# A change to a kernel

A Trainium2 kernel in raw Bass. Each change is traced through the code before it is run; then its result is given, and at the end why.

## The inputs

From the reference program:

~~~python
D_MODEL = 1024
BATCH = 1
SEQ = 512
DEPTH = 1
DEC_BATCH = 8
DEC_SEQ = 8
PAST_LEN = 4096
PAGE_SIZE = 128
EPS = 1e-6
D_FF = ((8 * D_MODEL // 3 + 127) // 128) * 128
GLA_WIDTH = D_MODEL // 2
GLA_HEADS = 4
GLA_DV = GLA_WIDTH // GLA_HEADS
GLA_DK = GLA_DV // 2
GLA_QK_WIDTH = GLA_HEADS * GLA_DK
GLA_GATE_RANK = 16
GLA_TAU = 16.0
GLA_CHUNK = 16
S5_WIDTH = D_MODEL - GLA_WIDTH
S5_P = 16
S5_GROUPS = S5_WIDTH // S5_P
S5_N = 64
S5_DT_MIN = 0.001
S5_DT_MAX = 0.1
MIX_WIDTH = GLA_WIDTH + S5_WIDTH
CROSS_HEADS = 4
CROSS_DH = D_MODEL // CROSS_HEADS
MEM_LEN = 256
IN_SIZES = (GLA_QK_WIDTH, GLA_QK_WIDTH, GLA_WIDTH, GLA_GATE_RANK, GLA_WIDTH, S5_WIDTH)
IN_WIDTH = sum(IN_SIZES)
SPLIT_POINTS = tuple(int(s) for s in np.cumsum(IN_SIZES)[:-1])
kernel_name = "hymba_gla_s5_macaron_decode_step"
~~~

The reference program's inputs, by name, type and shape:

~~~text
x_prompt: float32 [1, 512, 1024]
x_sample: float32 [8, 8, 1024]
state_gla: float32 [1, 8, 4, 64, 128]
state_s5_re: float32 [1, 8, 32, 64]
state_s5_im: float32 [1, 8, 32, 64]
cache_mem_k: float32 [1, 8, 256, 4, 256]
cache_mem_v: float32 [1, 8, 256, 4, 256]
mem_prompt: float32 [1, 256, 1024]
g_ffn1: float32 [1, 1024]
w_ffn1_gu: float32 [1, 1024, 5632]
w_ffn1_down: float32 [1, 2816, 1024]
g_mix: float32 [1, 1024]
w_in: float32 [1, 1024, 2064]
w_gla_gate: float32 [1, 16, 256]
b_gla_gate: float32 [1, 256]
g_gla_out: float32 [1, 128]
s5_lambda_re: float32 [1, 32, 64]
s5_lambda_im: float32 [1, 32, 64]
s5_log_dt: float32 [1, 32]
s5_b_re: float32 [1, 32, 64, 16]
s5_b_im: float32 [1, 32, 64, 16]
s5_c_re: float32 [1, 32, 16, 64]
s5_c_im: float32 [1, 32, 16, 64]
s5_d: float32 [1, 32, 16]
s5_w_glu: float32 [1, 32, 16, 16]
s5_b_glu: float32 [1, 32, 16]
w_out: float32 [1, 1024, 1024]
g_cross: float32 [1, 1024]
g_mem: float32 [1, 1024]
w_cq: float32 [1, 1024, 1024]
w_ckv: float32 [1, 1024, 2048]
w_co: float32 [1, 1024, 1024]
g_ffn2: float32 [1, 1024]
w_ffn2_gu: float32 [1, 1024, 5632]
w_ffn2_down: float32 [1, 2816, 1024]
g_final: float32 [1024]
~~~

## The kernel

This version passes the check below. Parts that the changes do not touch are left out, as marked.

~~~python
import math
from contextlib import ExitStack
import concourse.bass as bass
from concourse import mybir
F32 = mybir.dt.float32
F32R = mybir.dt.float32r
I32 = mybir.dt.int32
ALU = mybir.AluOpType
ACT = mybir.ActivationFunctionType
AX = mybir.AxisListType.X
P = 128
D = 1024
KD = D // P
TP, NB, BT = 512, 8, 8
TS = NB * BT
T = TP + TS
TH = T // 2
# ... lines 18 to 42 left out
def hymba_kernel(nc, A, O, consts):
    with ExitStack() as ctx:
        def sb(name, shape, dt=F32):
            return ctx.enter_context(nc.sbuf_tensor(name, shape, dt))
# ... lines 47 to 76 left out
        R = sb("R", [P, T])
        gua = sb("gua", [P, 3, T])
        gs, us, act = (gua[:, i, :] for i in range(3))
# ... lines 80 to 94 left out
        PS = ctx.enter_context(nc.psum_tensor("PS", [P, 8, 512], F32))
        def bank(b, *dims, at=0, rows=P):
# ... lines 97 to 99 left out
            v = PS[0:rows, :, :].rearrange("p b n -> p (b n)")[:, b * 512 + at:b * 512 + at + n]
# ... lines 101 to 107 left out
        KS = PR[:, 6:8, :]
        TOT = {1: zb, 2: gs.rearrange("p (f n) -> p f n", f=2), 4: view(MM, 10384, 2, T // 4), 8: view(MM, 8896, 2, T // 8),
               16: view(MM, 10672, 2, TP // 16), 32: view(MM, 9040, 2, TP // 32), 64: view(MM, 10736, 2, NCH)}
        vtok = view(MM, 4608, NT, H * DV)
        zg = gs[:]
        zt = sq[:]
        wgate = view(MM, 8896, H * DK)
        GATE_ROWS = (0, 32, 64, 112)
        bgate = view(MM, 9152, 2)
        ggla = view(MM, 9154, 1)
        wzg = view(MM, 9168, KD, RANK)
        Sall = view(Xs, 0, 2, NCH + 1, DV)
        S0 = view(Xs, 2304, 2, NB, DV)
        o_tok = view(Xs, 4352, 18, DV)
        ktok = view(Xs, 6912, NT, 2 * P)
        kem = view(Xs, 8192, NB, 2, DK)
        QM = view(MM, 9168, 2, NB, TS)
        SCp = view(MM, 7168, H, 4, CH)
        SCs = view(MM, 8192, 2, CH)
        osq = view(Hs, 4608, 18, DV)
        oss, oms, oroot, otmp = (view(MM, 10304 + 20 * i, 18) for i in range(4))
        og = view(AR, 4 * T, H, T)
        CA = view(MM, 0, G, L5 + 1, P5)
        tc = view(MM, 4608, G, C5P)
        sg = view(MM, 6656, G, C5P)
        sm = view(MM, 9296, 15, G)
        x0 = view(MM, 9776, NB, G)
        s1 = view(MM, 10032, NB, G)
        bglu = view(MM, 10288, 4)
        Win = view(Hs, 0, G, P)
        TT = view(Hs, 4096, G, P)
        bU, bV, BV, Bb = (view(AR, 512 * i, G, P5) for i in range(4))
        cU, cV = (view(AR, 2048 + 512 * i, G, P5) for i in range(2))
        pr, pi = (view(AR, 3072 + 288 * i, G, L5 + 1) for i in range(2))
        prr, pir = (view(AR, 3648 + 256 * i, G, L5) for i in range(2))
        x0s = view(AR, 4160, NB, G)
        dd = AR[0:P5, 4416:4416 + G]
        prep = AR[:, 4448:5120]
        WT = view(AR, 5120, G, L5, P5)
        Kt = AR[0:P5, 5120:9216].rearrange("p (g j) -> p g j", g=G)
        ktmp = AR[0:P5, 0:G * P5].rearrange("p (g q) -> p g q", g=G)
        nat = view(MM, 5120, 4, P)
        nat2 = view(MM, 5632, 4, P)
        gnat = nat2[0:6 * KD, 2, :]
        x0n = view(MM, 6144, 2, P)
        x0sn = view(MM, 6400, 2, P)
        u2 = view(AR, 0, G, C5)
        UT = AR[0:C5, 8 * T:8 * T + 4096].rearrange("p (g s q) -> p g s q", g=G, s=L5)
        zin = view(Hs, 0, G, C5P)
        zz = view(Hs, 2048, G, C5P)
        dw_buf = [view(Hs, 8192 + 512 * i, 448) for i in range(2)]
        Y2 = Hs[0:C5, 0:4096].rearrange("p (t j) -> p t j", t=L5)
        XS = view(AR, 12 * T, G, C5)
        keep5 = view(AR, 12 * T, G, C5P)
        wglu = view(Hs, 8704, 4, P)
        zT = view(Hs, 4608, 4, T)
        sig, sog = (view(MM, 1280, T), us), (gs, act)
        s1o = view(MM, 8448, 3, P)
        Snew = view(AR, 4 * T, 2, NB, DV)
        KVT = view(MM, 0, 16, M)
        KVN = view(MM, 4096, 2, 2 * D)
        mh = view(ARr, 8 * T, KD, M)
        ml = view(ARr, 0, KD, M)
        mnat = view(MM, 2048, 2, D)
        msq = view(MM, 0, D)
        mdiag = view(MM, 1024, 2, P)
        qT = PR[:, 0:8, :]
        PT = view(AR, 8 * T, H, 2, TP)
        KB = [view(Hs, 2048 * i, 2, D) for i in range(4)]
        KB += [view(Xs, 4096, 2, D), view(Xs, 6144, 2, D), KB[0], KB[1]]
        VB = [KB[2], KB[3], KB[4], KB[5], view(MM, 0, 2, D), view(MM, 2048, 2, D), view(AR, 2048, 2, D), KB[4]]
        KBT = [[view(Hs, 8192, 2, M), view(Hs, 8704, 2, M), view(AR, 8704, 2, M), view(MM, 10240, 2, M)],
               [view(Xs, 2048 + 512 * i, 2, M) for i in range(4)]]
        pp = view(Xs, 0, H, M)
        att = view(Xs, 1024, 16)
        os = view(Xs, 1040, 2, M)
        attd = view(Xs, 1552, 16)
        ppd = view(Xs, 8192, 2, M)
        qz = view(MM, 8192, KD, NB, 4 * BT)
        PTz = view(AR, 0, 2, H, NB, 4 * BT)
        ROWS = dict(prompt=(1, 2, 4, 5), decode=(3, 6))
        EXPS = dict(prompt=(4, 8, 13, 17), decode=(9, 18))
        TURNS = dict(prompt=(1, 2, 3, 5), decode=(4, 6))
        HK, PLAIN = KD // 2, 2
        xg = view(MM, 7168, HK, T)
        tok_h, tok_l = view(ARr, 0, HK, 4, TH), view(ARr, 8 * T, HK, 4, TH)
        tok_hf, tok_f = tok_h.bitcast(F32), view(AR, 8 * T, HK, 4, TH)
        sum3 = view(MM, 10240, HK, P)
        sums124 = bank(4, 3, HK * P)
        e1, e2, e4, e5 = (sq[:, i // 2, i % 2 * TH:i % 2 * TH + TH] for i in range(4))
        A11, A12, S1, S2, S4, A22, S3 = range(7)
        def operand(v, j, low):
            if j >= A22:
                return (xl if low else xh)[:, 0:HK, TH + P * (j - A22):TH + P * (j - A22 + 1)]
            return view(ARr, 16 * T + 1024 * (5 * (v % 2) + j) + 512 * low, HK, P)
        def operands(v, j, n, low):
            return view(ARr, 16 * T + 1024 * (5 * (v % 2) + j), n, 1024)[:, :, 512 * low:512 * low + 512]
        yy = PR[:, 0:8, :]
        YB = (4, 6, 0, 2, 4)
        yo = view(MM, 0, NT, D)
        yst = view(MM, NT * D, 3, NT)
        xsq = gua.rearrange("p i t -> p (i t)")[:, 0:D]
        xdiag = sq[:, 0, :]
        xin = view(MM, 0, NT, D)
        row_means, roots, row_tmp = mst[:, 6:6 + NT], mst[:, 12:12 + NT], mst[:, 18:18 + NT]
        groups = []
        def add(kind, src, nblk, K, row0, cols, **kw):
            n0 = sum(g["n"] for g in groups)
            at = cols
            if len(cols) == 3:
                c0, c1, step = cols
                at = [(i // 2) * step + (c0, c1)[i % 2] for i in range(nblk)]
            groups.append(dict(kind=kind, src=src, n=nblk, K=K, row0=row0, at=at, n0=n0, **kw))
        def ffn(which):
            f0 = 0
            for i, nf in enumerate(FGROUPS):
                add("gu", A[f"w_ffn{which}_gu"], 2 * nf, KD, 0, (f0 * P, F + f0 * P, P), f0=f0 + (which - 1) * FT,
                    seven=2 * nf if which == 1 else 2 * PLAIN if i == 0 else 0)
                add("down", A[f"w_ffn{which}_down"], KD, nf, f0 * P, (0, P, 2 * P),
                    norm=(1 if which == 1 else 4) if i == 2 else None, half=True)
                f0 += nf
        ffn(1)
        add("proj", A["w_in"], 8, KD, 0, [D + RANK + (4 + i) * P for i in range(4)] + [i * P for i in range(4)])
        add("proj", A["w_in"], 8, KD, 0, [(4 + i) * P for i in range(4)] + [D + RANK + i * P for i in range(4)])
        add("kv", A["w_ckv"], 16, KD, 0, (0, P, 2 * P))
        add("down", A["w_out"], KD, KD, 0, (0, P, 2 * P), norm=2, half=False)
        add("q", A["w_cq"], KD, KD, 0, (0, P, 2 * P))
        add("down", A["w_co"], KD, KD, 0, (0, P, 2 * P), norm=3, half=False)
        ffn(2)
        W_IN, KV, W_OUT, W_Q, W_O, FFN2 = 6, 8, 9, 10, 11, 12
        blocks = [(g, i) for g in groups for i in range(g["n"])]
        sevens = {n for n, (g, i) in enumerate(blocks) if i >= g.get("seven", g["n"])}
        units = [n for n in sorted(sevens) if blocks[n][1] % 2 == 0]
        FIRST_UNIT = [0]
        for i, nf in enumerate(FGROUPS):
            FIRST_UNIT.append(FIRST_UNIT[-1] + nf - (0 if i else PLAIN))
        def seq(n):
            return sum(1 for m in range(n) if m not in sevens)
        def last_unit(v):
            return min(x for x in FIRST_UNIT if x > v) - 1
        def after(v):
            return v + 1 if v + 1 not in FIRST_UNIT else None
        def u_bank(v):
            return 0 if (last_unit(v) - v) % 2 else 7
        def tile_of(v):
            return v + PLAIN - sum(nf for i, nf in enumerate(FGROUPS) if FIRST_UNIT[i + 1] <= v)
        gain_of = {0: G_FFN1, 1: G_MIX, 2: G_CROSS, 3: G_FFN2, 4: G_FINAL}
        s_load, s_const = S("s_load"), S("s_const")
        kb_in = [S(f"kb_in{i}") for i in range(4)]
        s_x = S("s_x")
        x_ev = [S("x_ev_a"), S("x_ev_v")]
        raw_in = [S(f"raw_in{i}") for i in range(4)]
        w_hi = S("w_hi")
        w_lo = S("w_lo")
        mm_done = S("mm_done")
        ps_free = S("ps_free")
        sq_ready, acc_ready = S("sq_ready"), S("acc_ready")
        x_hi, x_lo = S("x_hi"), S("x_lo")
        acc_zero = S("acc_zero")
        ss, rt, r_ready = S("ss"), S("rt"), S("r_ready")
        g_scaled, g_act, hid, hid_hi, hid_lo = (S(n) for n in (
            "g_scaled", "g_act", "hid", "hid_hi", "hid_lo"))
        gla_out, s5_out, kv_out = S("gla_out"), S("s5_out"), S("kv_out")
        y_out = S("y_out")
        POINT = {name: i + 1 for names in (
            ("c_mm", "x0_mm", "kt_mm", "zg_mm", "z_mm", "s1_mm", "kvs_mm"),
            ("wt_ok", "ca_ok", "tables_ok", "q_ok", "keep_ok", "ptz_zero"),
            ("ktd_ok", "wzg_ok", "zg_ok", "scan_ok", "s1_ok", "sp_ok", "s1o_ok", "qp_ok", "qm_ok", "oms_ok"))
            for i, name in enumerate(names)}
        def level_count(r):
            return 3 * r if r <= 4 else 12 + 2 * (r - 4)
        block = ctx.enter_context(nc.Block())
# ... lines 280 to 402 left out
        def _(e):
# ... lines 404 to 422 left out
            TTT, TSC = e.tensor_tensor, e.tensor_scalar
            def own(ins):
                mark(ins, "pool_own")
# ... lines 426 to 581 left out
            for v, n in enumerate(units):
# ... lines 583 to 586 left out
                TTT(operand(v, A22, 1), raw[:, (n + 1) % 4, 512:1024].rearrange("p (k n) -> p k n", k=HK),
# ... lines 588 to 590 left out
        def _(e):
# ... lines 592 to 594 left out
            def dense(n, par, K, xa, xb, width=TH, parts=2, ready=None, inside=None, each=None, ahead=False):
# ... lines 596 to 678 left out
            def s5_matrices():
                e.wait_ge(S("pool_points"), POINT["wt_ok"])
                e.wait_ge(S("pool_points"), POINT["ca_ok"])
                for r in range(8):
# ... lines 683 to 687 left out
                    if r == 1:
                        for i in range(8):
                            for q in range(4):
                                g = 8 * q + i
                                last = mm(PS[32 * q:32 * q + P5, 6 + i // 4, (i % 4) * P:(i % 4 + 1) * P], Bb[:, g, :],
# ... lines 693 to 707 left out
            def gate_rank(k0):
# ... lines 709 to 711 left out
                for j in range(2):
                    for c in range(4):
                        k = k0 + c
                        pair = wzg[:, k - c // 3:k + 2 - c // 3, :].rearrange("p k r -> p (k r)")
                        last = mm(PS[32 * c:32 * c + 32, 6 + j, 0:TH], pair, h[:, k, j * TH:(j + 1) * TH],
# ... lines 717 to 747 left out
            def gate_products(i):
# ... lines 749 to 751 left out
                for j in range(2):
                    last = mm(bank(4 + 2 * i + j, TH), wgate[:, i * P:(i + 1) * P], zg[:, j * TH:(j + 1) * TH])
# ... lines 754 to 783 left out
            def turn_v(j):
# ... lines 785 to 790 left out
                for hd in range(H):
                    if j < 4:
                        last = e.transpose(bank(6 + j % 2, P, at=hd * P), PR[:, 8 + hd, j * P:(j + 1) * P], ident)
                    else:
                        a = (hd % 2) * TS
                        last = mm(PS[a:a + TS, 6 + j % 2, hd // 2 * P:(hd // 2 + 1) * P], PR[:, 8 + hd, TP:T], ident)
                last.then_inc(S("vtok_mm"), 1)
            def glu(f):
# ... lines 799 to 805 left out
                for j in range(2):
                    last = mm(bank(4 + 2 * (f % 2) + j, TH), wglu[:, f, :], zT[:, f, j * TH:(j + 1) * TH])
# ... lines 808 to 849 left out
            def level(r):
# ... lines 851 to 861 left out
                for f in range(2):
                    for c in range(NCH):
                        for hd, a in heads(f):
                            o0, at = (c % 2) * CH, f * 4 * CH + (c // 2) * CH
                            last = mm(PS[o0:o0 + CH, 4 + 2 * (r % 2) + hd % 2, at:at + CH], KS[a:a + DK, f, c * CH:(c + 1) * CH],
# ... lines 867 to 869 left out
                if r <= 3:
                    if r >= 2:
                        e.wait_ge(S("lev_ok"), level_count(r - 2) + 3)
                    for f in range(2):
                        for hd, a in heads(f):
                            last = mm(PS[a:a + TS, 1 + 2 * (r % 2), f * CH:(f + 1) * CH], KS[a:a + DK, f, TP:T], qq[a:a + DK, f, TP:T])
                    last.then_inc(S("lev_mm"), 1)
            def turn_k():
                e.wait_ge(S("lev_g"), 12)
                e.wait_ge(S("lev_ok"), level_count(5) + 2)
                for j in range(NT):
                    if j == 4:
                        e.wait_ge(S("ktok_ok"), 1)
                    for f in range(2):
                        if j < 4:
                            last = e.transpose(bank(TURN_K[j], P, at=f * P), KS[:, f, j * P:(j + 1) * P], ident)
                        else:
                            for hd, a in heads(f):
                                last = mm(PS[a:a + TS, 6, f * DK:(f + 1) * DK], KS[a:a + DK, f, TP:T],
# ... lines 889 to 892 left out
            def chunk_states(f):
# ... lines 894 to 896 left out
                for c in range(NCH):
                    for hd, a in heads(f):
                        o0 = (c % 2) * CH
                        last = mm(PS[a:a + DK, state_bank(f, c), (c // 2) * DV:(c // 2 + 1) * DV],
# ... lines 901 to 903 left out
            def inside_chunks(hh):
# ... lines 905 to 907 left out
                for j in range(4):
                    for f in range(2):
                        for o0 in (0, CH):
                            at = (j % 2) * 2 * DV + f * DV
                            last = mm(PS[o0:o0 + CH, 4 + 2 * hh + j // 2, at:at + DV], SCp[o0:o0 + CH, 2 * f + hh, j, :],
# ... lines 913 to 915 left out
            def decode_outputs():
                e.wait_ge(S("st_ok"), NCH)
                for f in range(2):
                    for hd, a in heads(f):
                        mm(PS[a:a + TS, 3, f * DV:(f + 1) * DV], SCs[a:a + TS, f, :], vtok[a:a + TS, 4, f * DV:(f + 1) * DV],
# ... lines 921 to 923 left out
                for b in range(NB):
                    for f in range(2):
                        for hd, a in heads(f):
                            last = mm(PS[a:a + TS, 3, f * DV:(f + 1) * DV], QM[a:a + DK, f, b, :], S0[a:a + DK, f, b, :],
                                      start=False, stop=b == NB - 1, skip_group_check=True)
                last.then_inc(S("o_mm"), 1)
            def across_chunks():
                e.wait_ge(S("st_ok"), 2 * NCH)
                e.wait_ge(S("oin_mm"), 2)
                for jj in range(2):
                    for c in range(max(1, 4 * jj), 4 * jj + 4):
                        o0, j = (c % 2) * CH, c // 2
                        for f in range(2):
                            for hd, a in heads(f):
                                at = (j % 2) * 2 * DV + f * DV
                                last = mm(PS[o0:o0 + CH, 4 + 2 * (hd % 2) + jj, at:at + DV], QP[a:a + DK, f, c * CH:(c + 1) * CH],
# ... lines 940 to 954 left out
            def sample_products():
                e.wait_ge(S("kem_ok"), 1)
                for f in range(2):
                    for b in range(NB):
                        for hd, a in heads(f):
                            last = mm(PS[a:a + DK, 4 + 2 * f + b // 4, (b % 4) * DV:(b % 4 + 1) * DV],
# ... lines 961 to 983 left out
            def mix_part(b, i0, i1):
# ... lines 985 to 988 left out
                for i in range(i0, i1):
                    k = MIXED[i]
                    e.wait_ge(S("mix_ok"), i + 1)
                    for wi, (w, x) in enumerate(((wh, yh), (wh, yl), (wl, yh))):
                        for j in range(2):
                            last = mm(bank(2 * b + j, TH), w[:, b, k * P:(k + 1) * P], x[:, k, j * TH:(j + 1) * TH],
# ... lines 995 to 1058 left out
            def decode_scores(b):
# ... lines 1060 to 1063 left out
                for f in range(2):
                    for hd in range(H):
                        last = mm(PS[32 * hd:32 * hd + 32, 7, (b // 4) * M:(b // 4 + 1) * M], qz[:, 2 * hd + f, b, :],
# ... lines 1067 to 1075 left out
            def decode_values(c, b0=0, b1=4):
# ... lines 1077 to 1079 left out
                for b in range(4 * c + b0, 4 * c + b1):
                    e.wait_ge(kb_in[b % 4], 16 * (b // 4 + 4))
                    for j in range(2):
                        for hd in range(H):
                            last = mm(PS[32 * hd:32 * hd + 32, c, 0:CD], PTz[:, j, hd, b, :],
# ... lines 1085 to 1148 left out
            def product(v, j, b, x_h, x_l, begins=True):
                for k in range(HK):
                    for wi, (low, x) in enumerate(((0, x_h), (0, x_l), (1, x_h))):
                        last = mm(bank(b, TH), operand(v, j, low)[:, k, :], x[:, k, :], start=begins and k == 0 and wi == 0,
                                  stop=k == HK - 1 and wi == 2, skip_group_check=True)
                last.then_inc(S("pr_done"), 1)
            def unit(v):
                n, first, U = units[v], v in FIRST_UNIT, u_bank(v)
                lo, hi, lo_t, hi_t = slice(0, HK), slice(HK, KD), slice(0, TH), slice(TH, T)
# ... lines 1158 to 1168 left out
                else:
                    e.wait_ge(S("t1_lo"), HK)
                product(v, S1, 2, tok_h[:, :, 0, :], tok_l[:, :, 0, :])
                product(v, A12, 1, xh[:, hi, lo_t], xl[:, hi, lo_t])
                if v == 0:
                    e.wait_ge(S("t_lo"), HK)
# ... lines 1175 to 1185 left out
            for b in range(1, 2 * PLAIN):
# ... lines 1187 to 1217 left out
        def _(e):
# ... lines 1219 to 1251 left out
            def rms(m):
                e.wait_ge(ss, m + 1)
                mark(e.activation(R[:], bank(4, T), ACT.Ln, bias=eps[:]), "act_own")
                e.activation(R[:], R[:], ACT.Exp, scale=-0.5).then_inc(rt, 1)
            def ffn(gi, m):
                for i in range(len(FGROUPS)):
                    g, d = groups[gi + 2 * i], groups[gi + 2 * i + 1]
                    def hidden(i, n, par, g=g):
                        if par == 0:
                            e.wait_ge(g_scaled, i + (g["f0"] + 1))
                            e.activation(act[:], gs[:], ACT.Silu).then_inc(g_act, 1)
                        else:
                            e.wait_ge(hid, i + (g["f0"] + 1))
                            e.activation(chunk(yh, i), us[:], ACT.Copy).then_inc(hid_hi, 1)
# ... lines 1266 to 1326 left out
            def beside(b):
# ... lines 1328 to 1350 left out
                elif b == 9:
                    e.wait_ge(S("pe_points"), POINT["z_mm"])
                    for i in range(2):
                        mark(e.activation(zb[:, i, :].rearrange("p (a t) -> p a t", a=2), PS[:, 4 + 2 * i:6 + 2 * i, 0:TH], ACT.Identity,
# ... lines 1355 to 1376 left out
                elif b == 13:
# ... lines 1378 to 1381 left out
                    for f in range(4):
# ... lines 1383 to 1385 left out
                        e.activation(sig[f % 2].rearrange("p (a t) -> p a t", a=2), PS[:, 4 + 2 * (f % 2):6 + 2 * (f % 2), 0:TH], ACT.Sigmoid,
# ... lines 1387 to 1528 left out
            def high_last(v):
# ... lines 1530 to 1537 left out
                e.activation(operand(v, A22, 0), raw[:, n % 4, 512:1024].rearrange("p (k n) -> p k n", k=HK),
                             ACT.Copy).then_inc(S("hi_ok"), 1)
            def tokens_high(k):
                kk = k % HK
                if k < HK:
                    e.wait_ge(S("t_sum"), kk + 1)
                    e.activation(tok_h[:, kk, 0, :], tok_f[:, kk, 0, :], ACT.Copy).then_inc(S("t_hi"), 1)
                else:
                    e.wait_ge(S("t_sum"), HK + 3 * kk + 3)
# ... lines 1547 to 1549 left out
            for k in range(KD):
# ... lines 1551 to 1555 left out
                if k < HK:
                    e.activation(xg[:, k, :], h[:, k, :], ACT.Copy, scale=gains[:, G_FFN2, k:k + 1]).then_inc(S("xg_ok"), 1)
            def keep(v, done, out, b, **kw):
                e.wait_ge(S("pr_done"), 7 * v + done)
                e.activation(out, bank(b, TH), ACT.Copy, **kw).then_inc(S("e_ok"), 1)
            def unit(v):
# ... lines 1562 to 1574 left out
                e.wait_ge(g_scaled, FT + PLAIN + v + 1)
                e.wait_ge(hid, FT + PLAIN + v)
                e.activation(act[:], gs[:], ACT.Silu).then_inc(g_act, 1)
            def hidden_high(v):
                e.wait_ge(hid, FT + PLAIN + v + 1)
                e.activation(yh[:, tile_of(v), :], us[:], ACT.Copy).then_inc(hid_hi, 1)
            n0 = groups[FFN2]["n0"]
            for b in range(2 * PLAIN):
# ... lines 1583 to 1587 left out
                if b == 2 * PLAIN - 2:
                    high_gate(0)
                if b % 2 == 0:
                    e.wait_ge(g_scaled, FT + i + 1)
                    e.activation(act[:], gs[:], ACT.Silu).then_inc(g_act, 1)
                else:
                    if b == 2 * PLAIN - 1:
                        high_sums(0)
                    e.wait_ge(hid, FT + i + 1)
                    e.activation(yh[:, i, :], us[:], ACT.Copy).then_inc(hid_hi, 1)
            e.wait_ge(S("t_lo"), HK)
# ... lines 1599 to 1631 left out
        def _(e):
            mark = Mark(e)
            TTT, TSC, STT, CP = e.tensor_tensor, e.tensor_scalar, e.scalar_tensor_tensor, e.tensor_copy
            def own(ins):
                mark(ins, "dve_own")
# ... lines 1637 to 1663 left out
            def halves(b):
                return PS[:, b:b + 2, 0:TH]
# ... lines 1666 to 1680 left out
            def rms(m):
                if m == 0:
# ... lines 1683 to 1690 left out
                    mark(CP(R[:], bank(4, T)), "r_ready")
                    return
                e.wait_ge(rt, m + 1)
                newton(R[:], bank(4, T), gs[:], "r_ready")
# ... lines 1695 to 1707 left out
            def ffn(gi, m):
                for i in range(len(FGROUPS)):
                    g = groups[gi + 2 * i]
                    def hidden(i, n, par, g=g):
                        if par == 0:
                            TTT(two(gs[:]), halves(6 if n == 2 else 0), two(R[:]), ALU.mult).then_inc(g_scaled, 1)
                            e.wait_ge(g_scaled, i + (g["f0"] + 1))
                            e.sem_inc(ps_free, 1)
                        else:
                            TTT(two(us[:]), halves(2), two(R[:]), ALU.mult).then_inc(ps_free, 1)
                            e.wait_ge(ps_free, n + 3)
                            e.wait_ge(g_act, i + (g["f0"] + 1))
                            TTT(us[:], us[:], act[:], ALU.mult).then_inc(hid, 1)
                    def hidden_low(i, n, par, g=g):
                        if par:
                            e.wait_ge(hid, i + (g["f0"] + 1))
                            e.wait_ge(hid_hi, i + (g["f0"] + 1))
                            TTT(chunk(yl, i), us[:], chunk(yh, i).bitcast(F32), ALU.subtract).then_inc(hid_lo, 1)
# ... lines 1726 to 1729 left out
            def s5_turned():
                e.wait_ge(S("lam_mm"), 2)
                mark(CP(sm[:, 7:9, :], bank(4, 2, G)), "prep_in")
# ... lines 1733 to 1737 left out
                mark(CP(cU[0:64], cc[0:64]), "prep_in")
# ... lines 1739 to 1742 left out
                mark(CP(x0, bank(6, NB, G)), "prep_in")
                mark(CP(x0s, bank(6, NB, G, at=256)), "prep_in")
                mark(CP(gains[:, 1:, :].rearrange("p i k -> p (i k)"), bank(7, 5 * KD, at=KD)), "prep_in")
# ... lines 1746 to 1749 left out
            mark(CP(gains[:, G_FFN1, :], bank(1, KD)), "prep_in")
            for k in range(KD):
# ... lines 1752 to 1757 left out
                if k % 2:
                    CP(h[:, k, :], xt).then_inc(x_ev[1], 1)
# ... lines 1760 to 1764 left out
            for r in range(1, 8, 2):
                e.wait_ge(S("win_mm"), r + 1)
                mark(CP(Win[:, 4 * r:4 * r + 4, :], bank(5, 4, P)), "s5_v")
            e.wait_ge(S("pe_points"), POINT["kt_mm"])
            e.wait_ge(S("win_a"), 4)
            for q in range(4):
                mark(CP(Kt[:, 8 * q:8 * q + 8, :], PS[32 * q:32 * q + P5, 6:8, :].rearrange("p b (i j) -> p (b i) j", j=P)), "s5_v")
# ... lines 1772 to 1775 left out
            def proj(f0, scales):
                def body(i, n, par):
                    f = i * 2 + (f0 + par)
                    TTT(two(chunk(PR, f)), halves(2 * par), two(R[:]), ALU.mult).then_inc(ps_free, 1)
# ... lines 1780 to 1792 left out
            def rotate_back(half):
                gg = slice(16 * half, 16 * half + 16)
                own(CP(zin[64:128, gg], zz[0:64, gg]))
# ... lines 1796 to 1804 left out
            def beside(b):
                if b == 3:
                    e.wait_ge(S("cst_in"), 48)
                    e.wait_ge(S("pe_points"), POINT["zg_mm"])
                    point(TTT(two(zg), PS[:, 6:8, 0:TH], two(R[:]), ALU.mult), POINT["zg_ok"])
                elif b == 4:
                    e.wait_ge(S("tt_in"), 16 * L5)
                    for s in range(1, L5, 2):
                        e.wait_ge(S("ut_mm"), s + 1)
                        CP(UT[:, :, s, :], bank(4 + s % 4, G, P5, rows=C5)).then_inc(S("ut_v"), 1)
                elif b == 5:
                    for r in (0, 2, 4):
                        n = min(G, 7 * r + 7) - 7 * r
                        e.wait_ge(S("u2_mm"), r + 1)
                        mark(CP(u2[:, 7 * r:7 * r + n, :], bank(4 + r % 4, n, C5)), "u2_ok")
# ... lines 1820 to 1840 left out
                elif b == 12:
                    e.wait_ge(S("pe_points"), POINT["s1_mm"])
                    own(CP(s1o[:, 0:2, :], bank(6, 2, P)))
                    point(CP(s1o[0:G, 2, :], bank(6, P, at=2 * P, rows=G)), POINT["s1o_ok"])
                    for s in range(1, L5, 2):
                        e.wait_ge(S("zt_mm"), s + 1)
                        mark(CP(zT[:, :, s::L5], bank(5, 4, C5)), "zt_ok")
# ... lines 1848 to 1896 left out
            for b in range(16):
# ... lines 1898 to 1902 left out
                TTT(two(PR[:, b, :]), halves(2 * (b % 2)), two(R[:]), ALU.mult).then_inc(ps_free, 1)
# ... lines 1904 to 1906 left out
            def chunk_states(f):
                e.wait_ge(S("kv_mm"), f + 1)
                for c in range(NCH):
                    part = PS[:, (1 + 2 * (c % 2), 6 + c % 2)[f], (c // 2) * DV:(c // 2 + 1) * DV]
                    if c == 0:
                        ins = CP(Sall[:, f, 1, :], part)
# ... lines 1913 to 1946 left out
            def gated(i):
# ... lines 1948 to 1953 left out
                if i == 4:
                    for f in range(2):
                        diagonal = QM[:, f, :, :].rearrange("p b t -> p (b t)")
                        last = CP(bass.AP(diagonal.tensor, diagonal.offset, [diagonal.ap[0], [TS + BT, NB], [1, BT]]),
# ... lines 1958 to 1978 left out
            def sample_states(k):
                e.wait_ge(S("pe_points"), POINT["kvs_mm"])
                f, b0 = k // 2, (k % 2) * 4
                for b in range(b0, b0 + 4):
                    STT(Snew[:, f, b, :], S0[:, f, b, :], TOT[8][:, f, TP // BT + b:TP // BT + b + 1],
                        PS[:, 4 + 2 * f + b // 4, (b % 4) * DV:(b % 4 + 1) * DV], ALU.mult, ALU.add).then_inc(S("snew_ok"), 1)
# ... lines 1985 to 1996 left out
            def proj(f0):
                def body(i, n, par):
                    f = i * 2 + (f0 + par)
                    TTT(two(chunk(PR, f)), halves(2 * par), two(R[:]), ALU.mult).then_inc(ps_free, 1)
                return body
            def keep_memory(i, n, par):
                if n == groups[W_Q]["n0"] + 1:
                    for r in range(8):
                        e.wait_ge(S("nat_mm"), r + 1)
                        mark(CP(KVN[:, r // 4, (r % 4) * 512:(r % 4 + 1) * 512], bank(6 + r % 2, 512)), "nat_ok")
            e.wait_ge(gla_out, 64)
            group(W_Q, proj(0), hook=lambda: rms(2), after=keep_memory)
            def prompt_max(r):
                e.wait_ge(S("s_mm"), r + 1)
                own(e.tensor_reduce(att[:, 0:4], bank(0, H, M), AX, ALU.max))
                mark(TSC(att[:, 4:8], att[:, 0:4], -(CD ** -0.5), None, ALU.mult), "mx_ok")
            def prompt_probs(r):
                e.wait_ge(S("exp_ok"), EXPS["prompt"][r])
                own(e.reciprocal(att[:, 12:16], att[:, 8:12]))
                for hd in range(H):
                    own(TSC(pp[:, hd, :], pp[:, hd, :], att[:, 12 + hd:13 + hd], None, ALU.mult))
                e.sem_inc(S("p_ok"), 1)
            def prompt_turned(r):
                e.wait_ge(S("pt_mm"), TURNS["prompt"][r])
                mark(CP(PT[:, :, :, r * P:(r + 1) * P].rearrange("p h j t -> p (h j) t"), bank(2, 8, P)), "pt_ok")
            def decode_max(c):
                e.wait_ge(S("ssm_mm"), 4 * (c + 1))
                own(e.tensor_reduce(attd[:, c:c + 1], bank(7, M, at=c * M), AX, ALU.max))
                mark(TSC(attd[:, 4 + c:5 + c], attd[:, c:c + 1], -(CD ** -0.5), None, ALU.mult), "mx_ok")
            def decode_probs(c):
                e.wait_ge(S("exp_ok"), EXPS["decode"][c])
                own(e.reciprocal(attd[:, 12 + c:13 + c], attd[:, 8 + c:9 + c]))
                mark(TSC(ppd[:, c, :], ppd[:, c, :], attd[:, 12 + c:13 + c], None, ALU.mult), "p_ok")
            def decode_turned(c):
                e.wait_ge(S("pt_mm"), TURNS["decode"][c])
                e.wait_ge(S("pool_points"), POINT["ptz_zero"])
                for q in range(4):
                    own(CP(PTz[:, :, :, 4 * c + q, BT * q:BT * q + BT], bank(2, 2, H, 4, BT)[:, :, :, q, :]))
                e.sem_inc(S("pt_ok"), 1)
            def keep_keys(b):
                if b >= 2:
                    e.wait_ge(S("ssm_mm"), b - 1)
                for hd in (1, 3):
                    q = 4 * b + hd
                    e.wait_ge(S("kbt_mm"), q + 1)
                    CP(KBT[b % 2][hd].rearrange("p f m -> p (f m)"), bank(4 + q % 3, 512)).then_inc(S("kbt_v"), 1)
            def values_low(f):
                e.wait_ge(S("pv_hi"), f + 1)
                mark(TTT(yl[:, f, 0:TP], bank(4 + f % 2, TP), yh[:, f, 0:TP].bitcast(F32), ALU.subtract), "pv_lo")
            def decode_out(c):
                e.wait_ge(S("pvs_mm"), 4 * (c + 1))
                mark(CP(os[:, c, :], bank(c, M)), "os_ok")
            def decode_low(c):
                e.wait_ge(S("pvs_hi"), c + 1)
                tt = slice(TP + 32 * c, TP + 32 * c + 32)
                mark(TTT(yl[:, :, tt].rearrange("p (h f) t -> p f h t", f=2), bank(2 + c, 2, H, 32),
                         yh[:, :, tt].bitcast(F32).rearrange("p (h f) t -> p f h t", f=2), ALU.subtract), "pvs_lo")
            e.wait_ge(gla_out, 64)
            keep_keys(0)
            prompt_max(0)
            keep_keys(1)
            prompt_probs(0)
            keep_keys(2)
            prompt_max(1)
            prompt_turned(0)
            keep_keys(3)
            prompt_probs(1)
            keep_keys(4)
            decode_max(0)
            prompt_max(2)
            prompt_turned(1)
            keep_keys(5)
            decode_probs(0)
            prompt_probs(2)
            keep_keys(6)
            prompt_max(3)
            prompt_turned(2)
            keep_keys(7)
            decode_turned(0)
            prompt_probs(3)
            decode_max(1)
            prompt_turned(3)
            decode_probs(1)
            decode_out(0)
            values_low(0)
            values_low(1)
            decode_turned(1)
            for f in range(2, 5):
                values_low(f)
            decode_out(1)
            decode_low(0)
            values_low(5)
            values_low(6)
            decode_low(1)
            values_low(7)
            def raw_half(n, a):
                return raw[:, n % 4, 512 * a:512 * a + 512]
            def sum_of(j, v):
                g, u = units[v], units[v] + 1
                if j == S1:
                    e.wait_ge(raw_in[g % 4], 16 * (g // 4 + 1))
                    e.wait_ge(raw_in[u % 4], 16 * (u // 4 + 1))
                    if v:
                        e.wait_ge(S("lo_s"), 2 * v - 1)
                    ins = TTT(bank(4, 512), raw_half(u, 0), raw_half(u, 1), ALU.add)
                elif j == S2:
                    e.wait_ge(S("sum_ok"), 4 * v + 1)
                    ins = TTT(bank(5, 512), bank(4, 512), raw_half(g, 0), ALU.add)
                elif j == S3:
                    if v:
                        e.wait_ge(S("lo_s"), 2 * v)
                    ins = TTT(view(MM, 10240, 512), raw_half(g, 0), raw_half(u, 0), ALU.add)
                else:
                    e.wait_ge(S("sum_ok"), 4 * v + 2)
                    ins = TTT(bank(6, 512), bank(5, 512), raw_half(g, 1), ALU.add)
                ins.then_inc(S("sum_ok"), 1)
            def low_sums(v):
                e.wait_ge(S("hi_ok"), 4 * v + 2)
                TTT(operands(v, S1, 3, 1), sums124, operands(v, S1, 3, 0).bitcast(F32), ALU.subtract).then_inc(S("lo_s"), 1)
            def low_last(v):
                e.wait_ge(S("hi_ok"), 4 * v + 3)
                TTT(operand(v, S3, 1), sum3, operand(v, S3, 0).bitcast(F32), ALU.subtract).then_inc(S("lo_s"), 1)
            def tokens_low(k):
                kk = k % HK
                e.wait_ge(S("t_hi"), k + 1)
                if k < HK:
                    TTT(tok_l[:, kk, 0, :], tok_f[:, kk, 0, :], tok_hf[:, kk, 0, :], ALU.subtract).then_inc(S("t1_lo"), 1)
                else:
                    TTT(tok_l[:, kk, 1:4, :], tok_f[:, kk, 1:4, :], tok_hf[:, kk, 1:4, :], ALU.subtract).then_inc(S("t_lo"), 1)
            def token_sums(k):
                kk, gain = k % HK, gains[:, G_FFN2, k:k + 1]
                if k < HK:
                    e.wait_ge(S("xg_ok"), k + 1)
                    TTT(tok_f[:, k, 0, :], xg[:, k, 0:TH], xg[:, k, TH:T], ALU.subtract).then_inc(S("t_sum"), 1)
                else:
                    mark(STT(tok_f[:, kk, 1, :], h[:, k, TH:T], gain, xg[:, kk, TH:T], ALU.mult, ALU.subtract), "t_sum")
                    mark(STT(tok_f[:, kk, 2, :], tok_f[:, kk, 1, :], -1.0, xg[:, kk, 0:TH], ALU.mult, ALU.subtract), "t_sum")
                    STT(tok_f[:, kk, 3, :], h[:, k, 0:TH], gain, tok_f[:, kk, 2, :], ALU.mult, ALU.add).then_inc(S("t_sum"), 1)
                    mark.n["t_sum"] += 1
            n0 = groups[W_O]["n0"]
            mark.n["t_sum"] = HK
            for k in range(KD):
                n = n0 + k
                e.wait_ge(mm_done, n + 3)
                STT(two(h[:, k, :]), halves(2 * (k % 2)), 1.0, two(h[:, k, :]), ALU.mult, ALU.add).then_inc(ps_free, 1)
                conv(n + 2)
                if k:
                    tokens_low(k - 1)
                e.wait_ge(ps_free, n + 3)
                norm_in(3, k // 2, k % 2)
                token_sums(k)
            n0 = groups[FFN2]["n0"]
            for b in range(2 * PLAIN):
                n, i = n0 + b, b // 2
                if b == 0:
                    rms(3)
                    conv(n + 2)
                    tokens_low(KD - 1)
                e.wait_ge(mm_done, n + 3)
                if b % 2 == 0:
                    TTT(two(gs[:]), halves(0), two(R[:]), ALU.mult).then_inc(g_scaled, 1)
                    e.wait_ge(g_scaled, FT + i + 1)
                    e.sem_inc(ps_free, 1)
                    if b:
                        conv(n + 2)
                else:
                    TTT(two(us[:]), halves(2), two(R[:]), ALU.mult).then_inc(ps_free, 1)
                    e.wait_ge(ps_free, n + 3)
                    e.wait_ge(g_act, FT + i + 1)
                    TTT(us[:], us[:], act[:], ALU.mult).then_inc(hid, 1)
                    conv(n + 2)
                    if b == 2 * PLAIN - 1:
                        low_sums(0)
                    e.wait_ge(hid, FT + i + 1)
                    e.wait_ge(hid_hi, FT + i + 1)
                    TTT(yl[:, i, :], us[:], yh[:, i, :].bitcast(F32), ALU.subtract).then_inc(hid_lo, 1)
                if b == 2 * PLAIN - 2:
                    for j in (S1, S2, S3, S4):
                        sum_of(j, 0)
            def finish(v):
                e.wait_ge(S("pr_done"), 7 * v + 7)
                e.wait_ge(S("e_ok"), 4 * v + 4)
                TTT(two(us[:]), two(sq[:, 1, :]), bank(u_bank(v), TH)[:, None, :].broadcast_to([P, 2, TH]), ALU.subtract).then_inc(S("c_ok"), 1)
                e.wait_ge(S("c_ok"), 2 * v + 2)
                own(TTT(us[:], us[:], R[:], ALU.mult))
                e.wait_ge(g_act, FT + PLAIN + v + 1)
                TTT(us[:], us[:], act[:], ALU.mult).then_inc(hid, 1)
            def hidden_low(v):
                f = tile_of(v)
                e.wait_ge(hid, FT + PLAIN + v + 1)
                e.wait_ge(hid_hi, FT + PLAIN + v + 1)
                TTT(yl[:, f, :], us[:], yh[:, f, :].bitcast(F32), ALU.subtract).then_inc(hid_lo, 1)
            def unit(v):
                nxt, going = after(v), v not in FIRST_UNIT
                if nxt:
                    sum_of(S1, nxt)
                low_last(v)
                if nxt:
                    for j in (S2, S3, S4):
                        sum_of(j, nxt)
                else:
                    conv(units[v] + 2)
                if going:
                    finish(v - 1)
                low_sums(nxt) if nxt else conv(units[v] + 3)
                if going:
                    hidden_low(v - 1)
                e.wait_ge(S("pr_done"), 7 * v + 5)
                e.wait_ge(S("e_ok"), 4 * v + 3)
                e.wait_ge(g_act, FT + PLAIN + v)
                TTT(two(gs[:]), two(sq[:, 0, :]), halves(1), ALU.add).then_inc(S("c_ok"), 1)
                e.wait_ge(S("c_ok"), 2 * v + 1)
                TTT(gs[:], gs[:], R[:], ALU.mult).then_inc(g_scaled, 1)
            for i in range(3):
                for v in range(FIRST_UNIT[i], FIRST_UNIT[i + 1]):
                    unit(v)
                finish(v)
                hidden_low(v)
                g = groups[FFN2 + 2 * i + 1]
                for b in range(KD):
                    n = g["n0"] + b
                    e.wait_ge(mm_done, seq(n) + 3)
                    STT(two(h[:, b, :]), halves(2 * (b % 2)), 0.5, two(h[:, b, :]), ALU.mult, ALU.add).then_inc(ps_free, 1)
                    if n == len(blocks) - 1:
                        e.wait_ge(ps_free, seq(n) + 3)
                        TSC(yy[:, b, :], h[:, b, :], gains[:, G_FINAL, b:b + 1], None, ALU.mult).then_inc(S("yy_v"), 1)
                    if b < KD - 2:
                        conv(n + 2)
                    elif i < 2 and b == KD - 2:
                        for j in (S1, S2, S3, S4):
                            sum_of(j, v + 1)
                    elif i < 2:
                        low_sums(v + 1)
            e.wait_ge(rt, 5)
            inverse(yst[:, 0, :], bank(1, NT), yst[:, 1, :], "yst_ok")
            for j, at in ((0, 1), (2, 4)):
                e.wait_ge(S("y_tr"), at)
                mark(TSC(yo[:, j, :], bank(YB[j], D), yst[:, 0, j:j + 1], None, ALU.mult), "yo_d")
            e.wait_ge(S("y_tr"), 5)
            mark(TSC(yo[0:TS, 4, 0:D // 2], bank(YB[4], D // 2, rows=TS), yst[0:TS, 0, 4:5], None, ALU.mult), "yo_d")
_INS = ["x_prompt", "x_sample", "state_gla", "state_s5_re", "state_s5_im", "cache_mem_k", "cache_mem_v", "mem_prompt",
        "g_ffn1", "w_ffn1_gu", "w_ffn1_down", "g_mix", "w_in", "w_gla_gate", "b_gla_gate", "g_gla_out", "s5_lambda_re",
        "s5_lambda_im", "s5_log_dt", "s5_b_re", "s5_b_im", "s5_c_re", "s5_c_im", "s5_d", "s5_w_glu", "s5_b_glu", "w_out",
        "g_cross", "g_mem", "w_cq", "w_ckv", "w_co", "g_ffn2", "w_ffn2_gu", "w_ffn2_down", "g_final"]
_OUTS = [("y_p", (1, TP, D)), ("y_s", (NB, BT, D)), ("gla_p", (1, 1, H, DK, DV)), ("s5_re_p", (1, 1, G, N5)),
         ("s5_im_p", (1, 1, G, N5)), ("mem_k", (1, 1, M, H, CD)), ("mem_v", (1, 1, M, H, CD)),
         ("gla_s", (1, NB, H, DK, DV)), ("s5_re_s", (1, NB, G, N5)), ("s5_im_s", (1, NB, G, N5))]
def constants():
    import numpy as np
    c = np.zeros((P, C_END), np.float32)
    c[:, C_ID:C_ID + P] = np.eye(P)
    t = np.arange(T)
    c[:, C_SCAN:C_SCAN + T] = np.where(t < TP, t % CH, t % BT) != 0
    s, u = np.arange(P)[:, None] % CH, np.arange(CH)[None, :]
    levels = [s == u] + [(s // (2 * n) == u // (2 * n)) & (s % (2 * n) < n) & (u % (2 * n) >= n) for n in LEVELS]
    c[:, C_MASK:C_MASK + 7 * CH] = np.concatenate(levels, axis=1)
    c[:, C_CHUNK:C_CHUNK + C5P] = np.arange(C5P) != 0
    c[:, C_BATCH:C_BATCH + NB] = np.arange(P)[:, None] // BT == np.arange(NB)[None, :]
    return c
def kernel(**inputs):
    import numpy as _np
    import concourse.bacc as _bacc
    from concourse import mybir as _mybir
    from concourse.bass_utils import run_bass_kernel_spmd as _run
    nc = _bacc.Bacc("TRN2", target_bir_lowering=False, num_devices=1, dynamic_dma_scratch_size=1024)
    arrays, A, O = {}, {}, {}
    for name in _INS:
        a = _np.ascontiguousarray(inputs[name])
        arrays[f"in_{name}"] = a
        A[name] = nc.dram_tensor(f"in_{name}", a.shape, _mybir.dt.from_np(a.dtype), kind="ExternalInput").ap()
    c = constants()
    arrays["in_constants"] = c
    consts = nc.dram_tensor("in_constants", c.shape, _mybir.dt.float32, kind="ExternalInput").ap()
    for name, shape in _OUTS:
        O[name] = nc.dram_tensor(f"out_{name}", shape, _mybir.dt.float32, kind="ExternalOutput").ap()
    hymba_kernel(nc, A, O, consts)
    r = _run(nc, [arrays], core_ids=[0])
    return tuple(r.results[0][f"out_{name}"] for name, _ in _OUTS)
~~~

## The check

Each version is built for the chip and then run in the instruction-level simulator with its race detector on. The run must end, and the outputs must be finite and agree with the reference within bounds. A version can fail by a data race, a semaphore race, a deadlock, NaN or inf, wrong values, a read of memory that it has not written, or a refusal by the build. The simulator fills memory that was never written with NaN and refuses most reads of bytes that still belong to an earlier tile.

## Change 1, to the kernel above

~~~diff
--- before.py
+++ after.py
@@ -194,6 +194,7 @@
         tok_hf, tok_f = tok_h.bitcast(F32), view(AR, 8 * T, HK, 4, TH)
         sum3 = view(MM, 10240, HK, P)
         sums124 = bank(4, 3, HK * P)
+        Rp = PS[:, 0:4, TH:TH + T // 4]
         e1, e2, e4, e5 = (sq[:, i // 2, i % 2 * TH:i % 2 * TH + TH] for i in range(4))
         A11, A12, S1, S2, S4, A22, S3 = range(7)
         def operand(v, j, low):
@@ -2089,6 +2090,8 @@
             values_low(6)
             decode_low(1)
             values_low(7)
+            def four(ap):
+                return ap.rearrange("p (a t) -> p a t", a=4)
             def raw_half(n, a):
                 return raw[:, n % 4, 512 * a:512 * a + 512]
             def sum_of(j, v):
@@ -2171,6 +2174,7 @@
                     e.wait_ge(hid_hi, FT + i + 1)
                     TTT(yl[:, i, :], us[:], yh[:, i, :].bitcast(F32), ALU.subtract).then_inc(hid_lo, 1)
                 if b == 2 * PLAIN - 2:
+                    own(CP(Rp, four(R)))
                     for j in (S1, S2, S3, S4):
                         sum_of(j, 0)
             def finish(v):
@@ -2178,7 +2182,7 @@
                 e.wait_ge(S("e_ok"), 4 * v + 4)
                 TTT(two(us[:]), two(sq[:, 1, :]), bank(u_bank(v), TH)[:, None, :].broadcast_to([P, 2, TH]), ALU.subtract).then_inc(S("c_ok"), 1)
                 e.wait_ge(S("c_ok"), 2 * v + 2)
-                own(TTT(us[:], us[:], R[:], ALU.mult))
+                own(TTT(four(us), four(us), Rp, ALU.mult))
                 e.wait_ge(g_act, FT + PLAIN + v + 1)
                 TTT(us[:], us[:], act[:], ALU.mult).then_inc(hid, 1)
             def hidden_low(v):
@@ -2206,7 +2210,7 @@
                 e.wait_ge(g_act, FT + PLAIN + v)
                 TTT(two(gs[:]), two(sq[:, 0, :]), halves(1), ALU.add).then_inc(S("c_ok"), 1)
                 e.wait_ge(S("c_ok"), 2 * v + 1)
-                TTT(gs[:], gs[:], R[:], ALU.mult).then_inc(g_scaled, 1)
+                TTT(four(gs), four(gs), Rp, ALU.mult).then_inc(g_scaled, 1)
             for i in range(3):
                 for v in range(FIRST_UNIT[i], FIRST_UNIT[i + 1]):
                     unit(v)
~~~

### Trace

1. Hunks in order.
 - `Rp = PS[:, 0:4, TH:TH + T // 4]`: new PSUM view. T = 576 and TH = 288, so it covers banks 0 to 3, columns 288..431, on all 128 partitions, shape [128, 4, 144].
 - `four(ap)`: a [P, 576] to [P, 4, 144] view.
 - `own(CP(Rp, four(R)))`: a new VectorE copy at b == 2*PLAIN-2 = 2. It writes banks 0..3 and marks dve_own.
 - `finish(v)`: in1 changes from R to Rp, with us in place.
 - `unit(v)`: in1 changes from R to Rp, with gs in place, still incrementing g_scaled.

2. Shapes and legality. 4 × 144 = 576, so the element order matches `R[:]`. Column 431 is below 512, so each row stays inside its bank. R is a tensor handle rather than an AP, and `gua.rearrange(...)` already rearranges such a handle. us and gs are APs. The write to PSUM is fp32. Each multiply has one SBUF and one PSUM tensor input, within the one-PSUM-input rule. The operands are legal.

3. Is Rp written before its first read? `rms(3)` fills R at b = 0. The copy runs at b = 2. The first read is in `unit(0)`, later on the same VectorE queue. `own` marks the copy on dve_own; the body after that mark is left out. The first `unit(0)` multiply also waits on e_ok, pr_done and c_ok increments that come after the copy. The value is present.

4. Do other writers hit those bytes? Unit products write `bank(b, TH)`, columns 0..287. The dense blocks are read back through `halves`, `PS[:, b:b + 2, 0:TH]`, also columns 0..287. The weight sums S1, S2 and S4 sit in banks 4 to 6. `YB` reaches banks 0 to 3 and `bank(1, NT)` is used only at the end, after the last finish. A starting matmul clears written bits over the bank, but not data. No byte of Rp is overwritten in the printed lines while it is needed.

5. Byte-disjointness is not sufficient in PSUM. The Trainium skill's PSUM page says TensorE writing and VectorE reading or writing the same bank and quadrant at once is a collision, even at disjoint columns, and the guard must be by bank. Each new access therefore needs ordering against every matmul into banks 0 to 3.

6. The copy at b = 2. VectorE waits `mm_done, n + 3`, multiplies from `halves(0)`, waits g_scaled, does `e.sem_inc(ps_free, 1)`, then `conv(n + 2)`, then the copy. At this point block b = 3 is the next plain block for TensorE. Its result lands in banks 2 and 3, since VectorE reads it by `halves(2)`. Those banks were released by b = 1's `TTT(two(us[:]), halves(2), ...).then_inc(ps_free, 1)`, and its weights were converted by `conv(n + 2)` in trip b = 1. Nothing VectorE does at b = 2 before the copy waits for block 3: its mm_done wait names block 2. The wait for block 3 comes in trip b = 3, after the copy. TensorE can be running block 3's matmuls into banks 2 and 3 while the copy writes columns 288..431 of them. The waits inside `dense` are left out, but a wait there for this copy would need dve_own, and the diff adds none.

7. The multiply in `finish(v - 1)`, middle trip, v = 1. It is called inside `unit(1)` on VectorE, before the wait `pr_done, 7 * v + 5`. TensorE's unit(1) meanwhile issues `product(v, S1, 2, ...)` and `product(v, A12, 1, ...)`, into banks 2 and 1. The wait `pr_done, 7 * v + 7` with v = 0 only covers unit 0's products. Before the change this multiply touched only SBUF; now it reads banks 0..3. Some of TensorE's wait lines in `unit` are left out. Nothing visible holds banks 1 and 2 until this multiply, whose mark is dve_own; the hid increment comes only after it.

8. The multiply in `unit(v)`. After `c_ok, 2v + 1`, the gs multiply reads banks 0..3. VectorE has waited for only five of seven products. The remaining two finish the up half, whose result is read from `u_bank(v)`, 0 or 7. When that is bank 0 the read can meet a product there too. For the last unit of a run, last_unit(v) - v = 0 gives bank 7; the preceding one has bank 0.

9. Semaphore counts: g_scaled, hid and c_ok increments are unchanged. The copy adds one own mark that keeps its own count. No deadlock follows.

10. Weighing. Values, shapes and counts hold. The fault is co-residence of Rp with banks TensorE writes without ordering, met first at the b = 2 copy against block 3 in banks 2 and 3, then at each finish. The forecast is a PSUM bank conflict. The remaining doubt is whether the race detector judges by bank or by bytes, and the left-out TensorE waits.

Verdict before the run: it fails with a data race (chance of passing: 24 in 100).

### Result

The version failed with a data race.

~~~text
PsumBankConflict: PSUM bank conflict (core 0): DVE WRITE(PS) and the earlier PE WRITE(PS) both use PSUM bank 2, partitions 0-31, and nothing orders them: the earlier instruction is PE instruction #6833 and engine DVE is only synchronized with PE instructions through #6808.
Prior Instruction I-8887 :  PE Matmult out=[dt.float32@PS_set+1024:[[4096, 128], [1, 288]]] in=[dt.float32r@xh_set+2304:[[4608, 128], [1, 288]], dt.float32r@wh_set+1536:[[2048, 128], [1, 128]]] start_tensor_calc=False stop_tensor_calc=False tile_size=(128, 128) tile_position=(0, 0) 
Current Instruction I-15098 : DVE TensorCopy out=[dt.float32@PS_set+288:[[4096, 128], [512, 4], [1, 144]]] in=[dt.float32@R_set:[[576, 128], [1, 576]]]  update:S[dve_own]++1
~~~

## Trying a fix

Step 6 found it: VectorE's copy (I-15098) meets TensorE's #6833 in bank 2, while VectorE is synchronized only through #6808. Steps 7 and 8 name the sibling reads. Every Rp access needs quiet banks, and the release must follow it; banks 1 to 3 hold 3 × 192 columns.

~~~diff
--- before.py
+++ after.py
@@ -195,5 +195,5 @@
         sum3 = view(MM, 10240, HK, P)
         sums124 = bank(4, 3, HK * P)
-        Rp = PS[:, 0:4, TH:TH + T // 4]
+        Rp = PS[:, 1:4, TH:TH + T // 3]
         e1, e2, e4, e5 = (sq[:, i // 2, i % 2 * TH:i % 2 * TH + TH] for i in range(4))
         A11, A12, S1, S2, S4, A22, S3 = range(7)
@@ -2091,6 +2091,6 @@
             decode_low(1)
             values_low(7)
-            def four(ap):
-                return ap.rearrange("p (a t) -> p a t", a=4)
+            def three(ap):
+                return ap.rearrange("p (a t) -> p a t", a=3)
             def raw_half(n, a):
                 return raw[:, n % 4, 512 * a:512 * a + 512]
@@ -2164,4 +2164,6 @@
                         conv(n + 2)
                 else:
+                    if b == 2 * PLAIN - 1:
+                        own(CP(Rp, three(R)))
                     TTT(two(us[:]), halves(2), two(R[:]), ALU.mult).then_inc(ps_free, 1)
                     e.wait_ge(ps_free, n + 3)
@@ -2175,13 +2177,7 @@
                     TTT(yl[:, i, :], us[:], yh[:, i, :].bitcast(F32), ALU.subtract).then_inc(hid_lo, 1)
                 if b == 2 * PLAIN - 2:
-                    own(CP(Rp, four(R)))
                     for j in (S1, S2, S3, S4):
                         sum_of(j, 0)
             def finish(v):
-                e.wait_ge(S("pr_done"), 7 * v + 7)
-                e.wait_ge(S("e_ok"), 4 * v + 4)
-                TTT(two(us[:]), two(sq[:, 1, :]), bank(u_bank(v), TH)[:, None, :].broadcast_to([P, 2, TH]), ALU.subtract).then_inc(S("c_ok"), 1)
-                e.wait_ge(S("c_ok"), 2 * v + 2)
-                own(TTT(four(us), four(us), Rp, ALU.mult))
                 e.wait_ge(g_act, FT + PLAIN + v + 1)
                 TTT(us[:], us[:], act[:], ALU.mult).then_inc(hid, 1)
@@ -2206,10 +2202,14 @@
                 if going:
                     hidden_low(v - 1)
-                e.wait_ge(S("pr_done"), 7 * v + 5)
-                e.wait_ge(S("e_ok"), 4 * v + 3)
+                e.wait_ge(S("pr_done"), 7 * v + 7)
+                e.wait_ge(S("e_ok"), 4 * v + 4)
                 e.wait_ge(g_act, FT + PLAIN + v)
-                TTT(two(gs[:]), two(sq[:, 0, :]), halves(1), ALU.add).then_inc(S("c_ok"), 1)
-                e.wait_ge(S("c_ok"), 2 * v + 1)
-                TTT(four(gs), four(gs), Rp, ALU.mult).then_inc(g_scaled, 1)
+                own(TTT(two(gs[:]), two(sq[:, 0, :]), halves(1), ALU.add))
+                own(TTT(two(us[:]), two(sq[:, 1, :]), bank(u_bank(v), TH)[:, None, :].broadcast_to([P, 2, TH]), ALU.subtract))
+                own(TTT(three(us), three(us), Rp, ALU.mult))
+                TTT(three(gs), three(gs), Rp, ALU.mult).then_inc(g_scaled, 1)
+                e.wait_ge(g_scaled, FT + PLAIN + v + 1)
+                e.sem_inc(S("c_ok"), 1)
+                e.sem_inc(S("c_ok"), 1)
             for i in range(3):
                 for v in range(FIRST_UNIT[i], FIRST_UNIT[i + 1]):
~~~

The copy now follows block 3's mm_done and precedes its ps_free release. Both Rp reads follow all seven products and four keeps of their unit, and c_ok rises by two only afterwards. hidden_low has finished with us by then. The risks rest on left-out lines: ScalarE may make its fourth keep only after waiting for g_scaled, which would deadlock, or TensorE may enter banks 1 to 3 before its c_ok wait. Both look unlikely. Chance of passing: 70 in 100.

The patched version passed the check.

The run confirms that the message's conflict is gone and, since the check ended, that the deadlock the forecast feared is not there; the patched version was not run on a chip. The patch cures the fault by order and keeps `Rp` in PSUM. That TensorE enters banks 1 to 3 only after `c_ok` was a guess at left-out lines. Bank 1 was already released by `e.sem_inc(ps_free, 1)` in trip b = 2, before the copy, so what keeps TensorE out of bank 1 during the copy rests on left-out lines too. Gate sums now wait for seven products instead of five. No hunk was tested alone.

## Why change 1 failed

The rule that decides is by bank and 32-partition quadrant, from the Trainium skill's PSUM page: disjoint columns do not keep two engines apart. The page's measured collisions include a TensorE write with a VectorE write at disjoint columns, so overlap in time would harm a chip too. Before the change no such order was needed, because both multiplies took `R[:]` from SBUF and no copy wrote PSUM there.

The trace in hindsight. The trace's forecast was right. Step 6 decided it, with step 5's bank rule. One phrase of step 6 is false: "would need dve_own". `sum_of(S1, 0)` follows the copy on VectorE and increments `sum_ok`, so another semaphore could also have carried an order; the message shows none did.

The result settles step 10's doubt, since the checker judges by bank, and step 6's about the unseen waits in `dense`. Step 3's claim about `e_ok` and `pr_done` increments coming after the copy rests on left-out lines. The later conflicts of steps 7 and 8 are likely, but no run showed them, step 7 leans on unseen waits in TensorE's `unit`, and step 8 on the banks of its last two products, which are left out too. The patched version moves those reads together with the copy, so its pass does not show whether they would have failed.

To carry over. When a value is parked in unused columns of PSUM banks that matmuls still fill, check every access to it for order against every access by another engine to the same bank and quadrant, TensorE's writes and ScalarE's reads and writes alike, since disjoint columns do not protect it.
